# A change to a kernel

A Trainium2 kernel in raw Bass. Each change is traced through the code before it is run; then its result is given, and at the end why.

## The inputs

From the reference program:

~~~python
D_MODEL = 1024
BATCH = 1
SEQ = 512
DEPTH = 1
DEC_BATCH = 8
DEC_SEQ = 1
PAST_LEN = 2048
PAGE_SIZE = 128
HEAD_DIM = 64
MIX_WIDTH = D_MODEL
SGU_GROUPS = (MIX_WIDTH // 2) // HEAD_DIM
ATT_HEADS = (MIX_WIDTH // 2) // HEAD_DIM
SGU_WIDTH = SGU_GROUPS * HEAD_DIM
ATT_WIDTH = ATT_HEADS * HEAD_DIM
PROJ_COLS = 2 * SGU_WIDTH + 3 * ATT_WIDTH
CHUNK = 128
BLOCK = 128
DILATED_PATTERNS = ((128, 1), (512, 4), (2048, 16))
MAX_WINDOW = 2048
ROPE_THETA = 10000.0
N_EXPERT_GROUPS = 4
EXPERTS_PER_GROUP = 8
N_EXPERTS = N_EXPERT_GROUPS * EXPERTS_PER_GROUP
EXPERT_TOP_K = 2
D_EXPERT = 128
EPS = 1e-6
kernel_name = "hybrid_sgu_dilated_attn_hmoe_step"
_drawn_inputs = setup_inputs
def setup_inputs(seed: int = 0) -> dict:
    key = jax.random.key(seed)
    ks = jax.random.split(key, 20)
    f32 = jnp.float32
    nrm = lambda k, shape, scale: jax.random.normal(k, shape, f32) * scale
    buf = min(MAX_WINDOW, PAST_LEN)
    return {
        "x_prompt": nrm(ks[0], (BATCH, SEQ, D_MODEL), 1.0),
        "x_sample": nrm(ks[1], (DEC_BATCH, DEC_SEQ, D_MODEL), 1.0),
        "cache_win_k": nrm(ks[2], (DEPTH, DEC_BATCH, buf, ATT_HEADS, HEAD_DIM), 1.0),
        "cache_win_v": nrm(ks[3], (DEPTH, DEC_BATCH, buf, ATT_HEADS, HEAD_DIM), 1.0),
        "ln1_g": 1.0 + nrm(ks[4], (DEPTH, D_MODEL), 0.02),
        "w_in": nrm(ks[5], (DEPTH, D_MODEL, PROJ_COLS), D_MODEL ** -0.5),
        "sgu_norm_g": 1.0 + nrm(ks[6], (DEPTH, SGU_GROUPS, HEAD_DIM), 0.02),
        "sgu_w": nrm(ks[7], (DEPTH, SGU_GROUPS, CHUNK, CHUNK), CHUNK ** -0.5),
        "sgu_b": 1.0 + nrm(ks[8], (DEPTH, SGU_GROUPS, CHUNK), 0.02),
        "w_out": nrm(ks[9], (DEPTH, MIX_WIDTH, D_MODEL), MIX_WIDTH ** -0.5),
        "ln2_g": 1.0 + nrm(ks[10], (DEPTH, D_MODEL), 0.02),
        "w_router_group": nrm(ks[11], (DEPTH, D_MODEL, N_EXPERT_GROUPS), D_MODEL ** -0.5),
        "b_router_group": nrm(ks[12], (DEPTH, N_EXPERT_GROUPS), 0.01),
        "w_router_expert": nrm(ks[13], (DEPTH, D_MODEL, N_EXPERTS), D_MODEL ** -0.5),
        "b_router_expert": nrm(ks[14], (DEPTH, N_EXPERTS), 0.01),
        "w_gate": nrm(ks[15], (DEPTH, N_EXPERTS, D_MODEL, D_EXPERT), D_MODEL ** -0.5),
        "w_up": nrm(ks[16], (DEPTH, N_EXPERTS, D_MODEL, D_EXPERT), D_MODEL ** -0.5),
        "w_down": nrm(ks[17], (DEPTH, N_EXPERTS, D_EXPERT, D_MODEL), D_EXPERT ** -0.5),
        "lnf_g": 1.0 + nrm(ks[18], (D_MODEL,), 0.02),
    }
def setup_inputs(seed=0):
    import zlib
    import numpy as np
    out = dict(_drawn_inputs(seed))
    spreads = {}
    factors = {'sgu_norm_g': 2.786, 'ln2_g': 2.704, 'b_router_expert': 5.683, 'lnf_g': 2.908}
    for name, (base, spread) in spreads.items():
        noise = np.random.default_rng([zlib.crc32(name.encode()), seed]).standard_normal(out[name].shape)
        drawn = base * np.exp(spread * noise) if base else spread * noise
        out[name] = __import__('jax').numpy.asarray(drawn.astype(out[name].dtype))
    for name, factor in factors.items():
        out[name] = (out[name] * factor).astype(out[name].dtype)
    return out
~~~

## The kernel

This version passes the check below. Parts that the changes do not touch are left out, as marked.

~~~python
from contextlib import ExitStack
import numpy as np
import concourse.bass as bass
from concourse import mybir
F32 = mybir.dt.float32
I32 = mybir.dt.int32
F16 = mybir.dt.float16
ALU = mybir.AluOpType
ACT = mybir.ActivationFunctionType
AX = mybir.AxisListType.X
P = 128
D = 1024
KD = D // P
SEQ = 512
NS = 8
NT = SEQ // P + 1
HEADS, HD = 8, 64
W = HEADS * HD
PAST = 2048
DILATIONS = (1, 4, 16)
NPAT = len(DILATIONS)
NG, EPG = 4, 8
NE = NG * EPG
FE = 128
CAP = 64
# ... lines 26 to 31 stand in the diff
NEG = -1e30
H_UP, W_UP = 16.0, 64.0
UNDO = 1.0 / (H_UP * W_UP)
# ... lines 35 to 40 left out
C_ROPE = C_MASK + 4 * P
C_LTRI = C_ROPE + 2 * NT * HD
C_IOTA = C_LTRI + P
C_M100 = C_IOTA + TOTAL
C_ECODE = C_M100 + EPG
C_VAL = C_ECODE + NE
# ... lines 47 to 53 left out
def constants():
# ... lines 55 to 65 left out
    for t in range(NT):
        pos = (t * P + r if t < NT - 1 else np.full(P, PAST)).astype(np.float32)
        ang = (pos[:, None] * inv[None, :]).astype(np.float32).astype(np.float64)
        at = C_ROPE + t * HD
# ... lines 70 to 76 left out
    for k in range(2):
        for t in range(NT):
            at = C_VAL + 2 * (k * NT + t)
# ... lines 80 to 82 left out
    for part in range(2):
# ... lines 84 to 97 left out
GROUP_AT = {"u": 0, "va": W, "q": 2 * W, "k": 3 * W, "v": 4 * W}
W_ORDER = ["q", "k", "va", "v", "u"]
# ... lines 100 to 106 left out
TURN_BANK = [n % 2 for n in range(TURNS.index(("sgu", 0)))] + [1] * (NT - 1)
# ... lines 108 to 137 left out
def build(nc, x_prompt, x_sample, cache_k, cache_v, ln1_g, w_in, sgu_g, sgu_wt, sgu_w, sgu_bt, sgu_b,
# ... lines 139 to 141 left out
    q_dram = nc.dram_tensor("sample_q", (NS, W), F32, kind="Internal").ap()
    y2_dram = nc.dram_tensor("expert_rows", (2 * ROWS, D), F32, kind="Internal").ap()
    with ExitStack() as ctx:
        def sb(name, shape, dt=F32):
            return ctx.enter_context(nc.sbuf_tensor(name, shape, dt))
        def sem(name):
            return ctx.enter_context(nc.semaphore(name))
# ... lines 149 to 159 stand in the diff
        ltri = sb("ltri", [P, P])
        iota = sb("iota", [P, TOTAL])
        small = sb("small", [P, EPG + NE + 4 * NT + HEADS + NS + NS * HEADS + 1])
        sT = sb("sT", [P, NPAT, NS * HEADS])
        wr = sb("wr", [P, KD, NG + NE])
        rbias = sb("rbias", [P, NG + NE])
        negm = sb("negm", [P, 32])
        den = sb("den", [P, 32])
        stat = sb("stat", [P, 72])
        epsc = sb("epsc", [P, 1])
        flag = sb("flag", [P, 1], I32)
        def cut(base, at, *shape):
            n = int(np.prod(shape))
            v = base[:, at:at + n]
            if len(shape) == 2:
                return v.rearrange("p (a b) -> p a b", a=shape[0])
# ... lines 176 to 181 stand in the diff
        val = small[:, o:o + 4 * NT].rearrange("p (a v) -> p a v", v=2)
        o += 4 * NT
        hm2, bind2 = small[:, o:o + HEADS], small[:, o + HEADS:o + HEADS + NS]
# ... lines 185 to 187 left out
        qT = cut(big, 0, 4, SEQ)
        kT = cut(big, 2048, 4, SEQ)
        mask = cut(big, 4096, 512)
        qn = cut(big, 4608, 2, W)
        qs = cut(big, 5632, W)
        kn = cut(big, 6144, NT, W)
        vn = cut(big, 8704, NT, W)
# ... lines 195 to 198 left out
        diag = cut(big, 13312, NS * HEADS)[0:NS * HEADS]
        own = cut(big, 13376, NS * HEADS)[0:NS]
        vsplit = big[:, 13440:14976].bitcast(F16).rearrange("p (s a n) -> p s a n", s=2, a=NPAT)
        attT = big[:, 15872:17920].bitcast(F16).rearrange("p (a c n) -> p a c n", a=2, c=4)
        sqt = cut(big, 17920, W)
        hbuf = cut(big, 15872, 2, D)
        vv = cut(big, 18432, NT, W)
        uu = cut(big, 20992, NT, W)
        cos = cut(big, 23552, NT, HD)
        sin = cut(big, 23552 + NT * HD, NT, HD)
        bcol = cut(big, 24192, HEADS)
        w00 = cut(big, 24200, HEADS)[0:NS]
        b0 = cut(big, 24208, HEADS)[0:NS]
# ... lines 212 to 230 stand in the diff
        qb = cut(att, 3072, 2, 512)
        rtmp = cut(att, 0, W)
        vr = cut(vring, 0, 2, NPAT, W)
        h2n = cut(vring, 0, 2, D)
        wt = h2T
        gvb = gv[:, 0:W]
        sall = gv[0:NS * HEADS, 0:NPAT * P + 1]
        at = [0]
        def route(*shape):
            n = int(np.prod(shape))
            v = cut(att, at[0], *shape)
# ... lines 242 to 247 stand in the diff
        gpick = route(NT, NG)
        gidx = route(NT)
        lmul = route(NT, NE)
        sel = route(NT, EPG)
        sel2 = route(NT, EPG)
        pickt = route(NT, EPG)
        m12 = route(2, NT)
# ... lines 255 to 274 stand in the diff
        x_in = [sem(f"x_in{t}") for t in range(NT)]
        gain_in = sem("gain_in")
        ident_in, rope_in, mask_in, consts_in, gv_in, wt_in, wt_mask = [
            sem(n) for n in ("ident_in", "rope_in", "mask_in", "consts_in", "gv_in", "wt_in", "wt_masked")]
        w_loaded = [[sem(f"w_piece{i}_in_{place}") for i in range(PIECES)] for place in "ab"]
        kq_in = [sem(f"keys_and_q_in{i}") for i in range(2)]
        q_stored = sem("q_stored")
        v_in = [sem(f"v_in{i}") for i in range(2)]
        squares, h_ready = sem("squares"), sem("h_ready")
        tp_ready, tp_free_a, tp_free_d = sem("tp_ready"), sem("tp_free_scalar"), sem("tp_free_vector")
        turn_high, w_high, w_split, fin_high = sem("turn_high"), sem("w_high"), sem("w_split"), sem("fin_high")
        va_sum, va_root = sem("va_sum"), sem("va_root")
        acc_ready, free_d, free_a = sem("acc_ready"), sem("acc_free_vector"), sem("acc_free_scalar")
        q_ready, k_ready = sem("q_ready"), sem("k_ready")
        s_ready, masked_s, exp_done, p_scaled, p_turned, pt_copied, pv_done, att_high, att_low = [
            sem(n) for n in ("s_ready", "masked_s", "exp_done", "p_scaled", "p_turned", "pt_copied", "pv_done",
                             "att_high", "att_low")]
        ones_set, eps_set, rooted = sem("ones_set"), sem("eps_set"), sem("rooted")
        prods, sums = sem("prods"), sem("sums")
        self_s, st_ready, sall_ready, sexp, sp_ready, stb_ready, ptm_zeroed, ptm_ready, sample_pv, heads_masked, fin_ready, fin_copied, v_high, v_split = [
            sem(n) for n in ("self_s", "st_ready", "sall_ready", "sexp", "sp_ready", "stb_ready", "ptm_zeroed", "ptm_ready",
                             "sample_pv", "heads_masked", "fin_ready", "fin_copied", "v_high", "v_split")]
        va_ready, sgu_s_ready = sem("va_ready"), sem("sgu_s_ready")
        sq2, h2_ready, r_done = sem("sq2"), sem("h2_ready"), sem("router_done")
        h2w = [sem(f"h2_written{t}") for t in range(NT)]
        dv, dv_more = sem("vector_step"), sem("vector_step_more_rounds")
        gexp_in, gexp, eexp_in, eexp = sem("gexp_in"), sem("gexp"), sem("eexp_in"), sem("eexp")
# ... lines 302 to 316 stand in the diff
        xs = x_sample.rearrange("b a d -> (b a) d")
        w_in_v = w_in.rearrange("a (k p) n -> (a p) k n", p=P)
        w_out_v = w_out.rearrange("a (k p) n -> (a p) k n", p=P)
        gate_v = [w[0].rearrange("e (p k) f -> p e (k f)", k=KD) for w in (w_gate, w_up)]
        down_v = w_down[0].rearrange("e p n -> p e n")
# ... lines 322 to 327 left out
        def left(eng, unit):
            scalar, count = evacuated(UNIT[unit])
            eng.wait_ge(free_a if scalar else free_d, count)
# ... lines 331 to 341 stand in the diff
            sp.dma_start(x[:, 0, :], xp[0]).then_inc(x_in[0], 16)
            sp.dma_start(x[:, 1, :], xp[1]).then_inc(x_in[1], 16)
            def load_w(n):
                if n == 4:
                    sp.wait_ge(self_s, 1)
                    sp.wait_ge(tp_ready, TURN[("k", NT - 2)] + 1)
                    sp.wait_ge(out_k, 32)
                elif n >= 1:
                    sp.wait_ge(w_split, PIECES * n)
                if n < 5:
                    at = GROUP_AT[W_ORDER[n]]
                    src = w_in_v[:, :, at:at + W]
# ... lines 354 to 357 left out
            def load_k(b):
                if b >= 2:
                    sp.wait_ge(prods, b - 1)
# ... lines 361 to 383 left out
            sp.dma_start(iota[:, :], const[:, C_IOTA:C_IOTA + TOTAL]).then_inc(consts_in, 16)
# ... lines 385 to 411 left out
                load_v(b)
            sp.wait_ge(masked_s, len(TASKS))
            sp.wait_ge(s_ready, len(TASKS))
# ... lines 415 to 422 stand in the diff
            sp.wait_ge(tp_ready, TURN[("sgu", NT - 1)] + 1)
            sp.wait_ge(out_k, 32)
# ... lines 425 to 463 stand in the diff
                for k in range(2):
                    at = k * ROWS + t * P
                    sp.dma_start(rows[0:n, t, k], y2_dram[at:at + n, :]).then_inc(rows_in[t], 16)
            for i, t in enumerate(LAST_ORDER):
                sp.wait_ge(y_ready, i + 1)
                sp.dma_start(yp[t] if t < NT - 1 else ys, x[0:rows_of(t), t, :]).then_inc(y_out, 16)
            sp.wait_ge(y_out, 16 * NT)
        @block.gpsimd
        def _(pool):
# ... lines 473 to 476 left out
            for b in range(NS):
                if b == 3:
                    pool.wait_ge(k_ready, NT)
                    pool.dma_start(kp, kn[:, 0:4, :]).then_inc(out_k, 16)
                    pool.dma_start(k_sample.rearrange("a b t h d -> (a b t) (h d)"), kn[0:NS, 4, :]).then_inc(out_k, 16)
# ... lines 482 to 484 left out
                nc.gpsimd.tensor_tensor(
                    prod[:, :, :], kring[:, b % 2],
                    qb[:, b % 2, :].unsqueeze(1).to_broadcast([P, NPAT, W]), ALU.mult).then_inc(prods, 1)
            pool.wait_ge(prods, NS)
# ... lines 489 to 493 left out
            pool.dma_start(sgu_v_sample.rearrange("a b t h d -> (a b t) (h d)"), vn[0:NS, 4, :]).then_inc(out_s, 16)
            left(pool, ("v", NT - 1))
            pool.dma_start(vp, vv[:, 0:4, :]).then_inc(out_v, 16)
            pool.dma_start(v_sample.rearrange("a b t h d -> (a b t) (h d)"), vv[0:NS, 4, :]).then_inc(out_v, 16)
            for t in range(NT):
                pool.wait_ge(h2_ready, t + 1)
                pool.dma_start(h2_dram[t * P:t * P + rows_of(t), :], h2n[0:rows_of(t), t % 2, :]).then_inc(h2w[t], 16)
# ... lines 501 to 503 left out
            for t in range(NT):
                pool.wait_ge(h2w[t], 16)
            pool.wait_ge(tab_ready, 1)
            def gather(n, b, first=False):
                if not first:
                    pool.wait_ge(turned, n - 1)
                nc.gpsimd.tensor_copy(idxg[:, b:b + 1], tab[:, bass.ds(n, 1)]).then_inc(gidx_copied, 1)
                pool.wait_ge(gidx_copied, n + 1)
                nc.gpsimd.indirect_dma_start(
                    out=xg[:, b, :], out_offset=None, in_=h2_dram,
# ... lines 514 to 547 stand in the diff
        def _(act):
            act.dma_start(gain[:, :], ln1_g.partition_broadcast(P)).then_inc(gain_in, 16)
            act.dma_start(ident[:, :], const[:, C_IDENT:C_IDENT + P]).then_inc(ident_in, 16)
            def turn(unit, dst):
# ... lines 552 to 554 left out
                src = tp[TURN_BANK[n]][:, 0:4 * m].rearrange("p (c m) -> p c m", c=4)
                nc.scalar.activation(dst, src, ACT.Copy).then_inc(tp_free_a, 1)
            def turn_split(unit, dst):
# ... lines 558 to 561 left out
                nc.scalar.activation(dst, src, ACT.Copy, scale=H_UP).then_inc(turn_high, 1)
            def split_high(n, i):
# ... lines 564 to 566 left out
                nc.scalar.activation(wg[:, n % 2, 0, 2 * i:2 * i + 2, :], pieces(n)[i], ACT.Copy,
                                     scale=W_UP).then_inc(w_high, 1)
# ... lines 569 to 602 left out
            def copy_unit(unit, dst):
                n = UNIT[unit]
                act.wait_ge(acc_ready, n + 1)
                nc.scalar.activation(dst, acc[n % 2][0:dst.shape[0], 0:W], ACT.Copy, scale=UNDO).then_inc(free_a, 1)
# ... lines 607 to 609 left out
            def va(t):
# ... lines 611 to 616 left out
                nc.scalar.activation(sqt[0:rows], z, ACT.Square, scale=UNDO * HD ** -0.5).then_inc(free_a, 1)
# ... lines 618 to 631 left out
            def copy_pt(n):
# ... lines 633 to 636 left out
                nc.scalar.activation(pt_sb[:, n % 2, 0:width], ptb[:, 0:width], ACT.Copy).then_inc(pt_copied, 1)
            def high_v(b):
# ... lines 639 to 643 left out
                nc.scalar.activation(vsplit[:, 0], vr[:, b % 2], ACT.Copy, scale=V_UP).then_inc(v_high, 1)
            def high_att(t):
                act.wait_ge(pv_done, 4 * (t + 1))
                nc.scalar.activation(attT[:, 0, :, cols(t)], ovb[:, :].rearrange("p (c m) -> p c m", c=4), ACT.Copy,
                                     scale=H_UP).then_inc(att_high, 1)
# ... lines 649 to 674 left out
            nc.scalar.activation(hT[:, 0, 4:8, cols(NT - 1)], fin.rearrange("p (c b) -> p c b", c=4),
                                 ACT.Copy, scale=H_UP * UNDO_PV).then_inc(fin_high, 1)
# ... lines 677 to 681 left out
            def square2(t):
# ... lines 683 to 685 left out
                if t >= 2:
                    act.wait_ge(h2w[t - 2], 16)
# ... lines 688 to 691 left out
            def turn_h2(t):
                if t >= 1:
                    act.wait_ge(r_done, t)
                else:
                    act.wait_ge(acc_ready, UNIT[("mix", 3)] + 1)
                for c in range(2):
                    turn(("h2", 2 * t + c), h2T[:, 4 * c:4 * c + 4, 0:rows_of(t)])
            for t in range(NT):
                square2(t)
                turn_h2(t)
            act.wait_ge(gexp_in, 1)
# ... lines 703 to 769 stand in the diff
                nc.scalar.activation(hflat[0:n, 0:D], x[0:n, t, :], ACT.Square, scale=D ** -0.5,
                                     accum_out=stat[0:n, 24 + t:25 + t]).then_inc(sq3, 1)
                root(sq3, i + 1, stat[0:n, 24 + t:25 + t])
        @block.vector
        def _(dve):
# ... lines 775 to 780 left out
            def low(unit, dst):
# ... lines 782 to 785 left out
                V.scalar_tensor_tensor(out=dst[:, 1], in0=src, scalar=H_UP, in1=dst[:, 0],
                                       op0=ALU.mult, op1=ALU.subtract).then_inc(tp_free_d, 1)
# ... lines 788 to 792 left out
            def split_low(n, i):
                dve.wait_ge(w_high, PIECES * n + i + 1)
                V.scalar_tensor_tensor(out=wg[:, n % 2, 1, 2 * i:2 * i + 2, :], in0=pieces(n)[i], scalar=W_UP,
                                       in1=wg[:, n % 2, 0, 2 * i:2 * i + 2, :],
                                       op0=ALU.mult, op1=ALU.subtract).then_inc(w_split, 1)
# ... lines 798 to 804 left out
            def rope(kind, t):
# ... lines 806 to 811 left out
                half = HD // 2
# ... lines 813 to 819 left out
                V.tensor_tensor(t3[:, :, half:HD], z[:, :, 0:half], tb(sin, half, HD), ALU.mult).then_inc(free_d, 1)
# ... lines 821 to 823 left out
            def sum_prod(b):
                dve.wait_ge(prods, b + 1)
# ... lines 826 to 872 left out
            def low_att(t):
                dve.wait_ge(att_high, t + 1)
                V.scalar_tensor_tensor(out=attT[:, 1, :, cols(t)], in0=ovb[:, :].rearrange("p (c m) -> p c m", c=4),
                                       scalar=H_UP, in1=attT[:, 0, :, cols(t)],
                                       op0=ALU.mult, op1=ALU.subtract).then_inc(att_low, 1)
# ... lines 878 to 913 left out
            def sample_probs():
# ... lines 915 to 917 left out
                dve.wait_ge(prods, NS)
                V.tensor_scalar(diag, ident[0:R, 0:R], sall[:, NPAT * P:], None, ALU.mult).then_inc(sp_ready, 1)
            def sample_columns():
# ... lines 921 to 930 left out
                V.tensor_scalar(own, tp[1][0:NS, NPAT * R:(NPAT + 1) * R], P_UP * V_UP, None, ALU.mult).then_inc(ptm_ready, 1)
            def mix(j):
                u = UNIT[("mix", j)]
                dve.wait_ge(acc_ready, u + 1)
                for g in range(2):
                    cols_ = slice((2 * j + g) * HD, (2 * j + g + 1) * HD)
                    src = acc[u % 2][:, g * 256:(g + 1) * 256].rearrange("p (t n) -> p t n", t=4)
                    last = V.scalar_tensor_tensor(out=uu[:, 0:4, cols_], in0=src,
                                                  scalar=bcol[:, 2 * j + g:2 * j + g + 1], in1=uu[:, 0:4, cols_],
                                                  op0=ALU.add, op1=ALU.mult)
                last.then_inc(free_d, 1)
# ... lines 942 to 946 left out
            for n in range(len(TASKS)):
# ... lines 948 to 960 left out
                for b in VALUE_AFTER.get(n, []):
                    dve.wait_ge(v_high, b + 1)
                    V.scalar_tensor_tensor(out=vsplit[:, 1], in0=vr[:, b % 2], scalar=V_UP, in1=vsplit[:, 0],
                                           op0=ALU.mult, op1=ALU.subtract).then_inc(v_split, 1)
# ... lines 965 to 981 left out
            V.tensor_tensor(h8(masked), h8(tp[0][:, :]), g8(hm2), ALU.mult).then_inc(heads_masked, 1)
            low_att(NT - 2)
            dve.wait_ge(fin_high, 1)
            V.scalar_tensor_tensor(out=hT[:, 1, 4:8, cols(NT - 1)], in0=fin.rearrange("p (c b) -> p c b", c=4),
                                   scalar=H_UP * UNDO_PV, in1=hT[:, 0, 4:8, cols(NT - 1)],
                                   op0=ALU.mult, op1=ALU.subtract).then_inc(fin_copied, 1)
# ... lines 988 to 1019 left out
            dve.wait_ge(r_done, NT)
# ... lines 1021 to 1025 left out
            V.tensor_tensor(ge, L4, over_t(gmax, NG), ALU.subtract).then_inc(gexp_in, 1)
# ... lines 1027 to 1044 left out
            V.tensor_tensor(ex, m12[:, 1, :], m12[:, 0, :], ALU.subtract).then_inc(eexp_in, 1)
# ... lines 1046 to 1074 left out
            dve.wait_ge(h2w[NT - 1], 16)
            dve.wait_ge(h2w[NT - 2], 16)
            V.tensor_tensor(onehot_p, over_r(iota[:, 0:P], 2 * NT), over_t(r1, P), ALU.is_equal)
            def tables(part, a, b, bank, chain):
# ... lines 1079 to 1087 left out
                dve.wait_ge(tabs, part + 1)
                src = bank[:, 0:2 * m].rearrange("p (v n) -> p v n", v=2)
                tt = tabtmp[:, 0:2 * m].rearrange("p (v n) -> p v n", v=2)
                step(V.tensor_scalar(tt, src, 0.0, FAR, ALU.is_equal, ALU.mult), chain)
                dst = tab.rearrange("p (v n) -> p v n", v=2)[:, :, a:b]
                V.scalar_tensor_tensor(out=dst, in0=src, scalar=-1.0, in1=tt, op0=ALU.add, op1=ALU.add).then_inc(tab_ready, 1)
            tables(0, 0, PAIRS, tp[0], dv)
# ... lines 1095 to 1141 stand in the diff
                n = rows_of(t)
                xt = x[0:n, t, :]
                dve.wait_ge(rows_in[t], 32)
                step(V.scalar_tensor_tensor(out=xt, in0=rows[0:n, t, 0], scalar=gates[0:n, 0, t:t + 1], in1=xt,
                                            op0=ALU.mult, op1=ALU.add))
                V.scalar_tensor_tensor(out=xt, in0=rows[0:n, t, 1], scalar=gates[0:n, 1, t:t + 1], in1=xt,
# ... lines 1148 to 1162 left out
        def _(pe):
            T = nc.tensor
            def turns(unit, parts):
                n = TURN[unit]
                bank = TURN_BANK[n]
                if bank in TURN_BANK[:n]:
                    before = n - 1 - TURN_BANK[:n][::-1].index(bank)
                    wait_turned_out(pe, TURNS[before])
# ... lines 1171 to 1249 left out
            def turn_scores():
# ... lines 1251 to 1255 left out
                T.matmul(tp[0][0:R, 384:392], bindT, stat[0:NS, 32:40], start=True, stop=True).then_inc(st_ready, 1)
            def turn_probs():
# ... lines 1258 to 1260 left out
                T.matmul(tp[1][0:NS, NPAT * R:(NPAT + 1) * R], bind, diag, start=True, stop=True).then_inc(stb_ready, 1)
            def sample_values(b, p_):
# ... lines 1263 to 1267 left out
                first, last = b + p_ == 0, b == NS - 1 and p_ == NPAT - 1
# ... lines 1269 to 1318 left out
            def router(t):
# ... lines 1320 to 1324 left out
                ins.then_inc(r_done, 1)
# ... lines 1326 to 1329 left out
            def project_out(t, half):
# ... lines 1331 to 1333 left out
                pe.wait_ge(w_split, PIECES * (6 + half))
# ... lines 1335 to 1370 left out
            def table_sums(part, a, b):
                m = b - a
                pe.wait_ge(onehots, part + 1)
                for kt in range(2 * NT):
                    n = rows_of(kt % NT)
                    ins = T.matmul(tp[part][:, 0:2 * m], onehot_p[0:n, kt, :], val_q[part][0:n, kt, :, :],
                                   start=kt == 0, stop=kt == 2 * NT - 1)
                ins.then_inc(tabs, 1)
            for t in range(NT):
                ins = T.matmul(acc[1][:, 256:256 + NE], ones[:, :], M[:, t, :], start=t == 0, stop=t == NT - 1)
            ins.then_inc(cnt_ready, 1)
            wait_turned_out(pe, ("h2", 2 * NT - 1))
            table_sums(0, 0, PAIRS)
            def turn_x(n, b):
                pe.wait_ge(x_landed[b], gathered(n, b))
# ... lines 1386 to 1452 stand in the diff
    a = {k: np.asarray(v) for k, v in inputs.items()}
    sgu_w = a["sgu_w"][0]
    feeds = {
# ... lines 1456 to 1460 left out
        "sgu_bt": a["sgu_b"][0].T, "sgu_b0": a["sgu_b"][0, :, 0],
        "w_out": a["w_out"], "ln2_g": a["ln2_g"].reshape(-1),
        "w_router": np.concatenate([a["w_router_group"][0], a["w_router_expert"][0]], 1).reshape(P, KD, NG + NE),
# ... lines 1464 to 1482 left out
~~~

## The check

Each version is built for the chip and then run in the instruction-level simulator with its race detector on. The run must end, and the outputs must be finite and agree with the reference within bounds. A version can fail by a data race, a semaphore race, a deadlock, NaN or inf, wrong values, a read of memory that it has not written, or a refusal by the build. The simulator fills memory that was never written with NaN and refuses most reads of bytes that still belong to an earlier tile.

## Change 1, to the kernel above

~~~diff
--- before.py
+++ after.py
@@ -26,6 +26,7 @@
 PAIRS = NE // 2
 ROUNDS = -(-(SEQ + NS) // CAP)
 TOTAL = ROUNDS * PAIRS
+SLOTS = 6
 ROWS = SEQ + NS
 EPS = 1e-6
 SCALE = HD ** -0.5
@@ -149,11 +150,8 @@
         x = sb("x", [P, NT, D])
         hflat = sb("tokens_split", [P, KD * (SEQ + NS)])
         wflat = sb("weights_split", [P, 2 * KD * W])
-        att = sb("att", [P, 4096])
-        vring = sb("vring", [P, 3072])
-        h2T = sb("h2T", [P, KD, P])
+        mid = sb("middle", [P, 4096 + 3072 + KD * P + 512])
         gain = sb("gain", [P, D])
-        gv = sb("gv", [P, 512])
         big = sb("big", [P, 4 * 6144])
         ident = sb("ident", [P, P])
         ones = sb("ones", [P, P])
@@ -176,6 +174,8 @@
             if len(shape) == 3:
                 return v.rearrange("p (a b c) -> p a b c", a=shape[0], b=shape[1])
             return v
+        att, vring = mid[:, 0:4096], mid[:, 4096:7168]
+        h2T, gv = cut(mid, 7168, KD, P), mid[:, 8192:8704]
         m100 = small[:, 0:EPG]
         ecode = small[:, EPG:EPG + NE]
         o = EPG + NE
@@ -212,19 +212,16 @@
         ew = big[:, :].rearrange("p (s m e n) -> p s m e n", s=4, m=3, e=2)
         hT = hflat[:, :].bitcast(F16).rearrange("p (a k n) -> p a k n", a=2, k=KD)
         wg = wflat[:, :].bitcast(F16).rearrange("p (s a k n) -> p s a k n", s=2, a=2, k=KD)
-        pieces_a = [cut(vring, 1024 * i, 2, W) for i in range(3)] + [cut(h2T[:, :, :].rearrange("p k n -> p (k n)"), 0, 2, W)]
+        pieces_a = [cut(vring, 1024 * i, 2, W) for i in range(3)] + [cut(mid, 7168, 2, W)]
         pieces_b = [cut(big, 4608 + 1024 * i, 2, W) for i in range(PIECES)]
         def pieces(n):
             return pieces_a if n < 4 else pieces_b
         once = wflat[:, 0:6144].rearrange("p (m e n) -> p m e n", m=3, e=2)
-        places = [ew[:, slot] for slot in range(4)] + [once]
+        sixth = mid[:, 2048:8192].rearrange("p (m e n) -> p m e n", m=3, e=2)
+        places = [ew[:, slot] for slot in range(4)] + [once, sixth]
         yrow = cut(wflat, 6144, 2, D)
         xg = cut(hflat, 0, 2, D)
-        xsplit = hflat[:, 2048:4096].bitcast(F16).rearrange("p (b k a c) -> p b k a c", b=2, k=KD, a=2)
-        sg = cut(vring, 2048, 2, 2 * CAP)
-        hid = cut(vring, 2304, 2, 2 * CAP)
-        idxg = vring[:, 2560:2562].bitcast(I32)
-        idxs = vring[:, 2562:2564].bitcast(I32)
+        xT = cut(hflat, 2048, 2, KD, P)
         s_sb = cut(att, 0, 2, 512)
         p_sb = cut(att, 1024, 2, 512)
         pt_sb = cut(att, 2048, 2, 512)
@@ -242,6 +239,10 @@
             at[0] += n
             return v
         onehot_p = route(NT * P).bitcast(F16).rearrange("p (a b) -> p a b", a=2 * NT)
+        r4, gates, table = route(2 * NT), route(2, NT), route(2 * TOTAL)
+        sg, hid, hidT = route(2, FE), route(2, P), route(2, P)
+        idxg, idxs = route(2).bitcast(I32), route(2).bitcast(I32)
+        assert at[0] <= 2048
         L = route(NT, NG + NE)
         gmax, gsum, gp = route(NT), route(NT), route(NT)
         ge = route(NT, NG)
@@ -255,20 +256,16 @@
         i12 = route(2, NT)
         o12 = route(2 * NT, EPG)
         ex = route(NT)
-        gates = route(2, NT)
         O = route(2, NT, NE)
         M = route(NT, NE)
         X = route(NT, NE)
         OX = route(2 * NT, NE)
-        rk, rm, r1, r2, r3, r4, rk2, rk3 = [route(2 * NT) for _ in range(8)]
-        table = route(2 * TOTAL)
-        tabtmp = route(2 * PAIRS * (ROUNDS - 1))
-        assert at[0] <= 3072
-        esplit = [v.bitcast(F16).rearrange("p (a k f) -> p a k f", a=2, k=KD) for v in (
-            att[:, 3072:4096], h2T[:, :, :].rearrange("p k n -> p (k n)"), vring[:, 0:1024], vring[:, 1024:2048])]
+        rk, rm, r1, r2, r3, rk2, rk3 = [route(2 * NT) for _ in range(7)]
+        assert at[0] <= 4096
+        tabtmp = wflat[:, 7680:7680 + 2 * PAIRS * (ROUNDS - 1)]
         tab = table.bitcast(I32)
-        val_q = [cut(vring[:, 2564:3072].bitcast(F16), 0, 2 * NT, 2, PAIRS),
-                 cut(vring[:, :].bitcast(F16), 0, 2 * NT, 2, TOTAL - PAIRS)]
+        val_q = [cut(gv[:, :].bitcast(F16), 0, 2 * NT, 2, PAIRS),
+                 cut(wflat[:, 6144:7680].bitcast(F16), 0, 2 * NT, 2, TOTAL - PAIRS)]
         banks = [ctx.enter_context(nc.psum_tensor(f"bank{i}", [P, 512], F32)) for i in range(8)]
         acc, tp, sbk, ptb, ovb = banks[0:2], banks[2:4], banks[4:6], banks[6], banks[7]
         fin = ptb[:, 512 - 4 * NS:512]
@@ -302,15 +299,15 @@
         picks, ranks, onehots, tabs, tab_ready, flag_ready, cnt_ready = [
             sem(n) for n in ("picks", "ranks", "onehots", "tabs", "tab_ready", "flag_ready", "cnt_ready")]
         zeroed = sem("zeroed")
-        gu_in = [[sem(f"{m}_in{i}") for i in range(5)] for m in ("gate", "up")]
-        down_in = [sem(f"down_in{i}") for i in range(5)]
+        gu_in = [sem(f"gate_up_in{i}") for i in range(SLOTS)]
+        down_in = [sem(f"down_in{i}") for i in range(SLOTS)]
         gidx_copied, sidx_copied = sem("gidx_copied"), sem("sidx_copied")
         x_landed = [sem(f"x_landed{i}") for i in range(2)]
         y_landed = [sem(f"y_landed{i}") for i in range(2)]
-        e_high, e_split, x_high = sem("expert_high"), sem("expert_split"), sem("x_high")
-        turned, x_split, gu_parts, silu_done, hid_done, down_done, y_copied = [
-            sem(n) for n in ("turned", "x_split", "gate_up_parts", "silu_done", "hid_done", "down_done", "y_copied")]
-        rows_ready, out_k, out_v, out_s, y_out = sem("rows_ready"), sem("out_k"), sem("out_v"), sem("out_s"), sem("y_out")
+        turned, xt_a, xt_d, gu_done, silu_done, hid_done, hid_turned, hid_copied, down_done, y_a, y_d = [
+            sem(n) for n in ("turned", "x_copied_scalar", "x_copied_vector", "gate_up_done", "silu_done", "hid_done",
+                             "hid_turned", "hid_copied", "down_done", "y_copied_scalar", "y_copied_vector")]
+        out_k, out_v, out_s, y_out = sem("out_k"), sem("out_v"), sem("out_s"), sem("y_out")
         rows_in = [sem(f"rows_in{t}") for t in range(NT)]
         mixed, sq3, y_ready = sem("mixed"), sem("sq3"), sem("y_ready")
         xp = x_prompt.rearrange("a (t p) d -> (a t) p d", p=P)
@@ -331,11 +328,10 @@
         def wait_turned_out(eng, unit):
             split, count = turned_out(TURN[unit])
             eng.wait_ge(tp_free_d if split else tp_free_a, count)
-        def gate_up_loads(sp, slot, pair):
-            for m in range(2):
-                sp.dma_start(places[slot][:, m], gate_v[m][:, bass.ds(pair, 2), :]).then_inc(gu_in[m][slot], 16)
-        def down_load(sp, slot, pair):
-            sp.dma_start(places[slot][:, 2], down_v[:, bass.ds(pair, 2), :]).then_inc(down_in[slot], 16)
+        def gate_up_load(sp, j, m):
+            sp.dma_start(places[j % SLOTS][:, m], gate_v[m][:, 2 * j:2 * j + 2, :]).then_inc(gu_in[j % SLOTS], 16)
+        def down_load(sp, j):
+            sp.dma_start(places[j % SLOTS][:, 2], down_v[:, 2 * j:2 * j + 2, :]).then_inc(down_in[j % SLOTS], 16)
         block = ctx.enter_context(nc.Block())
         @block.sync
         def _(sp):
@@ -415,8 +411,11 @@
             sp.wait_ge(self_s, 1)
             sp.wait_ge(prods, NS)
             sp.wait_ge(w_split, 7 * PIECES)
-            gate_up_loads(sp, 0, 0)
-            down_load(sp, 0, 0)
+            def whole(j):
+                gate_up_load(sp, j, 0)
+                gate_up_load(sp, j, 1)
+                down_load(sp, j)
+            whole(0)
             sp.wait_ge(sums, NS)
             sp.wait_ge(acc_ready, UNIT[("mix", 3)] + 1)
             sp.wait_ge(sgu_s_ready, 1)
@@ -425,39 +424,39 @@
             sp.wait_ge(out_s, 16)
             sp.wait_ge(fin_ready, 1)
             sp.wait_ge(h2w[0], 16)
-            gate_up_loads(sp, 1, 2)
-            down_load(sp, 1, 2)
+            whole(1)
             sp.wait_ge(out_v, 32)
             sp.wait_ge(h2w[1], 16)
-            gate_up_loads(sp, 3, 6)
-            down_load(sp, 3, 6)
+            whole(3)
             sp.wait_ge(acc_ready, UNIT[("out", 2 * NT - 1)] + 1)
-            gate_up_loads(sp, 2, 4)
-            down_load(sp, 2, 4)
-            gate_up_loads(sp, 4, 8)
-            down_load(sp, 4, 8)
-            for n in range(5, PAIRS):
-                used = n - 4 if n < 9 else n - 3
-                before = (n - 2) % 4
-                if n > 5:
-                    sp.wait_ge(gu_in[1][before], weights(n - 1, before))
-                sp.wait_ge(e_split, 4 * used)
-                gate_up_loads(sp, (n - 1) % 4, 2 * n)
-                if n > 5:
-                    sp.wait_ge(down_in[before], weights(n - 1, before))
-                sp.wait_ge(down_done, used)
-                down_load(sp, (n - 1) % 4, 2 * n)
+            whole(2)
+            whole(4)
+            for t in range(NT):
+                sp.wait_ge(h2w[t], 16)
+            sp.wait_ge(r_done, NT)
+            gate_up_load(sp, 5, 1)
+            down_load(sp, 5)
+            sp.wait_ge(tab_ready, 1)
+            gate_up_load(sp, 5, 0)
+            def reload(base, j):
+                n, gone = base + j, last_use(j)
+                sp.wait_ge(gu_done, n - (gone - 1))
+                gate_up_load(sp, j, 0)
+                gate_up_load(sp, j, 1)
+                sp.wait_ge(down_done, n - (gone - 1))
+                down_load(sp, j)
+            for j in range(SLOTS, PAIRS):
+                reload(0, j)
             sp.wait_ge(flag_ready, 1)
             more = sp.value_load(flag[0:1, 0:1], min_val=0, max_val=1)
             with sp.If(more > 0):
-                with sp.Fori(PAIRS, TOTAL - PAIRS + 1, PAIRS) as r:
-                    with sp.Fori(0, PAIRS - 3, 4) as i:
-                        for j in range(4):
-                            sp.wait_ge(e_split, (r + i + (j - 3)) * 4)
-                            gate_up_loads(sp, (j + 3) % 4, i * 2 + 2 * j)
-                            sp.wait_ge(down_done, r + i + (j - 3))
-                            down_load(sp, (j + 3) % 4, i * 2 + 2 * j)
-            sp.wait_ge(rows_ready, 1)
+                with sp.Fori(PAIRS, TOTAL - PAIRS + 1, PAIRS) as base:
+                    for j in range(PAIRS):
+                        reload(base, j)
+                for b in range(2):
+                    sp.wait_ge(y_landed[b], 8 * TOTAL)
+            for b in range(2):
+                sp.wait_ge(y_landed[b], 8 * PAIRS)
             rows = big[:, 0:2 * NT * D].rearrange("p (t k n) -> p t k n", t=NT, k=2)
             for t in LAST_ORDER:
                 n = rows_of(t)
@@ -514,34 +513,32 @@
                     in_offset=bass.IndirectOffsetOnAxis(ap=idxg[:, b:b + 1], axis=0),
                     bounds_check=n + (ROWS - 1), oob_is_err=False).then_inc(x_landed[b], 16)
             def scatter(n, b):
-                pool.wait_ge(y_copied, n + 1)
                 nc.gpsimd.tensor_copy(idxs[:, b:b + 1], tab[:, bass.ds(n + TOTAL, 1)]).then_inc(sidx_copied, 1)
                 pool.wait_ge(sidx_copied, n + 1)
+                pool.wait_ge(y_a, n + 1)
+                pool.wait_ge(y_d, n + 1)
                 nc.gpsimd.indirect_dma_start(
                     out=y2_dram, out_offset=bass.IndirectOffsetOnAxis(ap=idxs[:, b:b + 1], axis=0),
                     in_=yrow[:, b, :], in_offset=None,
                     bounds_check=n + (2 * ROWS - 1), oob_is_err=False).then_inc(y_landed[b], 16)
-            def work(first, last):
-                gather(first, 0, first == 0)
-                gather(first + 1, 1, first == 0)
-                gather(first + 2, 0)
-                with pool.Fori(first, last - 7, 4) as i:
-                    for j in range(4):
-                        gather(i + (j + 3), (j + 1) % 2)
-                        scatter(i + j, j % 2)
-                for n in range(last - 4, last):
-                    if n + 3 < last:
-                        gather(n + 3, (n + 1) % 2)
-                    scatter(n, n % 2)
+            def work(base):
+                for j in range(4):
+                    gather(base + j, j % 2, isinstance(base, int) and j < 2)
+                for j in range(PAIRS):
+                    if j + 4 < PAIRS:
+                        gather(base + (j + 4), j % 2)
+                    if j >= 2 or not isinstance(base, int):
+                        pool.wait_ge(y_landed[j % 2], base * 8 + 16 * (j // 2))
+                    scatter(base + j, j % 2)
                 for b in range(2):
-                    pool.wait_ge(y_landed[b], 8 * last)
-            work(0, PAIRS)
+                    pool.wait_ge(y_landed[b], base * 8 + 8 * PAIRS)
+            work(0)
             pool.wait_ge(flag_ready, 1)
             more = pool.value_load(flag[0:1, 0:1], min_val=0, max_val=1)
             with pool.If(more > 0):
                 pool.wait_ge(tab_ready, 2)
-                work(PAIRS, TOTAL)
-            pool.drain().then_inc(rows_ready, 1)
+                with pool.Fori(PAIRS, TOTAL - PAIRS + 1, PAIRS) as base:
+                    work(base)
             for s_, n_ in ((out_k, 32), (out_v, 32), (out_s, 16)):
                 pool.wait_ge(s_, n_)
         @block.scalar
@@ -703,67 +700,39 @@
             nc.scalar.activation(ge, ge, ACT.Exp).then_inc(gexp, 1)
             act.wait_ge(eexp_in, 1)
             nc.scalar.activation(ex, ex, ACT.Exp).then_inc(eexp, 1)
-            def high_e(n, slot, q):
-                act.wait_ge(gu_in[q // 2][slot], weights(n, slot))
-                if not isinstance(n, int) or n > 0:
-                    act.wait_ge(gu_parts, n * 4 + (q - 3))
-                nc.scalar.activation(esplit[q][:, 0], places[slot][:, q // 2, q % 2, :].rearrange("p (k f) -> p k f", k=KD),
-                                     ACT.Copy, scale=W_UP).then_inc(e_high, 1)
-            act.wait_ge(prods, NS)
-            high_e(0, 0, 0)
-            act.wait_ge(r_done, NT)
-            high_e(0, 0, 1)
-            for t in range(NT):
-                act.wait_ge(h2w[t], 16)
-            high_e(0, 0, 2)
-            high_e(0, 0, 3)
             act.wait_ge(h2_ready, NT)
             act.dma_start(gain[:, :], lnf_g.partition_broadcast(P)).then_inc(gain_in, 16)
-            def high_x(n, b):
+            def copy_x(n, b):
                 act.wait_ge(turned, n + 1)
-                for c in range(2):
-                    last = nc.scalar.activation(xsplit[:, b, 4 * c:4 * c + 4, 0, :], sbk[c][:, :].rearrange("p (k c) -> p k c", k=4),
-                                                ACT.Copy, scale=H_UP)
-                last.then_inc(x_high, 1)
+                nc.scalar.activation(xT[:, b, 0:4, :], sbk[0][:, :].rearrange("p (k c) -> p k c", k=4),
+                                     ACT.Copy).then_inc(xt_a, 1)
             def silu(n, b):
-                act.wait_ge(gu_parts, n * 4 + 2)
-                nc.scalar.activation(sg[:, b], ptb[:, 0:2 * CAP], ACT.Silu, scale=UNDO).then_inc(silu_done, 1)
+                act.wait_ge(gu_done, n + 1)
+                nc.scalar.activation(sg[:, b], (ptb, ovb)[b][:, 0:FE], ACT.Silu).then_inc(silu_done, 1)
+            def copy_hidden(n, b):
+                act.wait_ge(hid_turned, n + 1)
+                nc.scalar.activation(hidT[:, b], (ptb, ovb)[b][:, 2 * FE:2 * FE + P], ACT.Copy).then_inc(hid_copied, 1)
             def copy_y(n, b, first=False):
                 act.wait_ge(down_done, n + 1)
                 if not first:
                     act.wait_ge(y_landed[b], scattered(n, b))
-                for half in range(2):
-                    last = nc.scalar.activation(yrow[:, b, half * 512:(half + 1) * 512], (acc, tp)[b][half][:, :], ACT.Copy)
-                last.then_inc(y_copied, 1)
-            def middle(n, b, slot, first=False):
-                high_e(n + 1, slot, 0)
-                silu(n, b)
-                high_x(n + 1, 1 - b)
-                high_e(n + 1, slot, 1)
-                copy_y(n, b, first)
-                high_e(n + 1, slot, 2)
-                high_e(n + 1, slot, 3)
-            def work(first, last):
-                if first > 0:
-                    act.wait_ge(tabs, 2)
-                    for q in range(4):
-                        high_e(first, (first - 1) % 4, q)
-                high_x(first, 0)
-                if first == 0:
-                    for n in range(4):
-                        middle(n, n % 2, n + 1, n < 2)
-                with act.Fori(4 if first == 0 else first, last - 7, 4) as i:
-                    for j in range(4):
-                        middle(i + j, j % 2, j)
-                for n in range(last - 4, last - 1):
-                    middle(n, n % 2, n % 4)
-                silu(last - 1, 1)
-                copy_y(last - 1, 1)
-            work(0, PAIRS)
+                nc.scalar.activation(yrow[:, b, 0:512], (acc, tp)[b][0][:, :], ACT.Copy).then_inc(y_a, 1)
+            def work(base):
+                copy_x(base, 0)
+                for j in range(PAIRS):
+                    silu(base + j, j % 2)
+                    if j + 1 < PAIRS:
+                        copy_x(base + (j + 1), (j + 1) % 2)
+                    if j >= 1:
+                        copy_y(base + (j - 1), (j - 1) % 2, isinstance(base, int) and j <= 2)
+                    copy_hidden(base + j, j % 2)
+                copy_y(base + (PAIRS - 1), 1)
+            work(0)
             act.wait_ge(flag_ready, 1)
             more = act.value_load(flag[0:1, 0:1], min_val=0, max_val=1)
             with act.If(more > 0):
-                work(PAIRS, TOTAL)
+                with act.Fori(PAIRS, TOTAL - PAIRS + 1, PAIRS) as base:
+                    work(base)
             for i, t in enumerate(LAST_ORDER):
                 n = rows_of(t)
                 act.wait_ge(mixed, i + 1)
@@ -1095,47 +1064,34 @@
             dve.wait_ge(cnt_ready, 1)
             step(V.tensor_reduce(rk[:, 0:1], acc[1][:, 256:256 + NE], AX, ALU.max))
             V.tensor_scalar(flag[:, :], rk[:, 0:1], float(CAP), None, ALU.is_gt).then_inc(flag_ready, 1)
-            def low_e(n, slot, q):
-                dve.wait_ge(e_high, n * 4 + (q + 1))
-                V.scalar_tensor_tensor(out=esplit[q][:, 1], in0=places[slot][:, q // 2, q % 2, :].rearrange("p (k f) -> p k f", k=KD),
-                                       scalar=W_UP, in1=esplit[q][:, 0], op0=ALU.mult, op1=ALU.subtract).then_inc(e_split, 1)
-            def low_x(n, b):
-                dve.wait_ge(x_high, n + 1)
-                for c in range(2):
-                    last = V.scalar_tensor_tensor(out=xsplit[:, b, 4 * c:4 * c + 4, 1, :],
-                                                  in0=sbk[c][:, :].rearrange("p (k c) -> p k c", k=4), scalar=H_UP,
-                                                  in1=xsplit[:, b, 4 * c:4 * c + 4, 0, :], op0=ALU.mult, op1=ALU.subtract)
-                last.then_inc(x_split, 1)
+            def copy_x(n, b):
+                dve.wait_ge(turned, n + 1)
+                V.tensor_copy(xT[:, b, 4:8, :], sbk[1][:, :].rearrange("p (k c) -> p k c", k=4)).then_inc(xt_d, 1)
             def hidden(n, b):
-                dve.wait_ge(gu_parts, n * 4 + 4)
                 dve.wait_ge(silu_done, n + 1)
-                V.scalar_tensor_tensor(out=hid[:, b], in0=ovb[:, 0:2 * CAP], scalar=UNDO, in1=sg[:, b],
-                                       op0=ALU.mult, op1=ALU.mult).then_inc(hid_done, 1)
-            def middle(n, b, slot):
-                low_e(n + 1, slot, 0)
-                hidden(n, b)
-                low_x(n + 1, 1 - b)
-                for q in range(1, 4):
-                    low_e(n + 1, slot, q)
-            def work(first, last):
-                for q in range(4):
-                    low_e(first, 0 if first == 0 else (first - 1) % 4, q)
-                low_x(first, 0)
-                if first == 0:
-                    for n in range(4):
-                        middle(n, n % 2, n + 1)
-                with dve.Fori(4 if first == 0 else first, last - 7, 4) as i:
-                    for j in range(4):
-                        middle(i + j, j % 2, j)
-                for n in range(last - 4, last - 1):
-                    middle(n, n % 2, n % 4)
-                hidden(last - 1, 1)
-            work(0, PAIRS)
+                V.tensor_tensor(hid[:, b], (ptb, ovb)[b][:, FE:2 * FE], sg[:, b], ALU.mult).then_inc(hid_done, 1)
+            def copy_y(n, b, first=False):
+                dve.wait_ge(down_done, n + 1)
+                if not first:
+                    dve.wait_ge(y_landed[b], scattered(n, b))
+                V.tensor_copy(yrow[:, b, 512:1024], (acc, tp)[b][1][:, :]).then_inc(y_d, 1)
+            def work(base):
+                copy_x(base, 0)
+                for j in range(PAIRS):
+                    hidden(base + j, j % 2)
+                    if j + 1 < PAIRS:
+                        copy_x(base + (j + 1), (j + 1) % 2)
+                    if j >= 1:
+                        copy_y(base + (j - 1), (j - 1) % 2, isinstance(base, int) and j <= 2)
+                copy_y(base + (PAIRS - 1), 1)
+            work(0)
             more = dve.value_load(flag[0:1, 0:1], min_val=0, max_val=1)
             with dve.If(more > 0):
-                dve.wait_ge(gu_parts, 4 * PAIRS)
+                for b in range(2):
+                    dve.wait_ge(y_landed[b], 8 * PAIRS)
                 tables(1, PAIRS, TOTAL, tp[1], dv_more)
-                work(PAIRS, TOTAL)
+                with dve.Fori(PAIRS, TOTAL - PAIRS + 1, PAIRS) as base:
+                    work(base)
             rows = big[:, 0:2 * NT * D].rearrange("p (t k n) -> p t k n", t=NT, k=2)
             dve.wait_ge(gain_in, 48)
             def add_rows(t):
@@ -1386,67 +1342,60 @@
                 for k in range(KD):
                     ins = T.transpose(sbk[k // 4][:, (k % 4) * P:(k % 4 + 1) * P], xg[:, b, k * P:(k + 1) * P], ident[:, :])
                 ins.then_inc(turned, 1)
-            def gate_up(n, b):
-                pe.wait_ge(x_split, n + 1)
-                for q in range(4):
-                    pe.wait_ge(e_split, n * 4 + (q + 1))
-                    e = q % 2
-                    for k in range(KD):
-                        for part, high_low in ((0, 0), (0, 1), (1, 0)):
-                            ins = T.matmul((ptb, ovb)[q // 2][:, e * CAP:(e + 1) * CAP], esplit[q][:, part, k, :],
-                                           xsplit[:, b, k, high_low, e * CAP:(e + 1) * CAP],
-                                           start=k + part + high_low == 0, stop=k == KD - 1 and part == 1)
-                    ins.then_inc(gu_parts, 1)
-            def down(n, j, b, first=False):
+            def gate_up(base, j):
+                n, b, slot = base + j, j % 2, j % SLOTS
+                pe.wait_ge(xt_a, n + 1)
+                pe.wait_ge(xt_d, n + 1)
+                pe.wait_ge(gu_in[slot], base * (2 * LOADS[slot]) + 32 * (j // SLOTS + 1))
+                for k in range(KD):
+                    for e in range(2):
+                        ins = T.matmul((ptb, ovb)[b][e * CAP:(e + 1) * CAP, 0:2 * FE], xT[:, b, k, e * CAP:(e + 1) * CAP],
+                                       places[slot][:, 0:2, e, k * FE:(k + 1) * FE], start=k == 0, stop=k == KD - 1)
+                ins.then_inc(gu_done, 1)
+            def turn_hidden(n, b):
                 pe.wait_ge(hid_done, n + 1)
-                pe.wait_ge(down_in[j], weights(n, j))
-                if not first:
-                    pe.wait_ge(y_copied, n - 1)
-                for e in range(2):
-                    for half in range(2):
-                        ins = T.matmul((acc, tp)[b][half][e * CAP:(e + 1) * CAP, :], hid[:, b, e * CAP:(e + 1) * CAP],
-                                       places[j][:, 2, e, half * 512:(half + 1) * 512], start=True, stop=True)
+                T.transpose((ptb, ovb)[b][:, 2 * FE:2 * FE + P], hid[:, b], ident[:, :]).then_inc(hid_turned, 1)
+            def down(base, j):
+                n, b, slot = base + j, j % 2, j % SLOTS
+                pe.wait_ge(hid_copied, n + 1)
+                pe.wait_ge(down_in[slot], base * LOADS[slot] + 16 * (j // SLOTS + 1))
+                if j >= 2 or not isinstance(base, int):
+                    pe.wait_ge(y_a, n - 1)
+                    pe.wait_ge(y_d, n - 1)
+                for half in range(2):
+                    for e in range(2):
+                        ins = T.matmul((acc, tp)[b][half][e * CAP:(e + 1) * CAP, :], hidT[:, b, e * CAP:(e + 1) * CAP],
+                                       places[slot][:, 2, e, half * 512:(half + 1) * 512], start=True, stop=True)
                 ins.then_inc(down_done, 1)
-            def work(first, last):
-                turn_x(first, 0)
-                start = first
-                if first == 0:
-                    start = 5
-                    for n in range(start):
-                        gate_up(n, n % 2)
-                        turn_x(n + 1, (n + 1) % 2)
-                        if n == 0:
-                            pe.wait_ge(flag_ready, 1)
-                            pe.wait_ge(tab_ready, 1)
-                        down(n, n, n % 2, n < 2)
-                rest = (last - start - 1) % 4 + 1
-                with pe.Fori(start, last - rest - 3, 4) as i:
-                    for j in range(4):
-                        slot, b = (start + j - 1) % 4, (start + j) % 2
-                        gate_up(i + j, b)
-                        turn_x(i + (j + 1), 1 - b)
-                        down(i + j, slot, b)
-                for n in range(last - rest, last):
-                    slot, b = (n - 1) % 4, n % 2
-                    gate_up(n, b)
-                    if n + 1 < last:
-                        turn_x(n + 1, 1 - b)
-                    down(n, slot, b)
-            work(0, PAIRS)
+            def work(base):
+                turn_x(base, 0)
+                for j in range(PAIRS):
+                    gate_up(base, j)
+                    if j + 1 < PAIRS:
+                        turn_x(base + (j + 1), (j + 1) % 2)
+                    if j >= 1:
+                        down(base, j - 1)
+                    if isinstance(base, int) and j == 0:
+                        pe.wait_ge(flag_ready, 1)
+                        pe.wait_ge(tab_ready, 1)
+                    turn_hidden(base + j, j % 2)
+                down(base, PAIRS - 1)
+            work(0)
             more = pe.value_load(flag[0:1, 0:1], min_val=0, max_val=1)
             with pe.If(more > 0):
-                pe.wait_ge(y_copied, PAIRS)
+                pe.wait_ge(y_a, PAIRS)
+                pe.wait_ge(y_d, PAIRS)
                 table_sums(1, PAIRS, TOTAL)
                 pe.wait_ge(tab_ready, 2)
-                work(PAIRS, TOTAL)
+                with pe.Fori(PAIRS, TOTAL - PAIRS + 1, PAIRS) as base:
+                    work(base)
 def scattered(n, b):
     return (n - b) * 8
 def gathered(n, b):
     return (n - b) * 8 + 16
-def weights(n, j):
-    if isinstance(n, int) and n < 5:
-        return 16
-    return (n - (j + 1)) * 4 + 16
+LOADS = [len(range(slot, PAIRS, SLOTS)) for slot in range(SLOTS)]
+def last_use(j):
+    return SLOTS if j >= SLOTS else j + PAIRS - range(j, PAIRS, SLOTS)[-1]
 def kernel(**inputs):
     import concourse.bacc as bacc
     from concourse.bass_utils import run_bass_kernel_spmd
~~~

### Trace

1. The diff, in order:
- `SLOTS = 6` is new; TOTAL = ROUNDS * PAIRS = 9 * 16 = 144.
- `att`, `vring`, `h2T` and `gv` become views of one `mid` tensor: 0:4096, 4096:7168, 7168:8192, 8192:8704.
- `pieces_a[3]` becomes `cut(mid, 7168, ...)`. A sixth weight place is `mid[:, 2048:8192]`. `xT` replaces `xsplit`, and `esplit` goes.
- Router scratch: `r4, gates, table, sg, hid, hidT, idxg, idxs` move first, under an assert of 2048; the rest follows up to 4096. `tabtmp` goes to wflat 7680 and `val_q` to gv and wflat.
- Semaphores: `gu_in` and `down_in` have six entries; the split semaphores are replaced by `xt_a/xt_d`, `hid_turned`, `hid_copied`, `y_a/y_d`.
- SP: loads by slot, `reload`, and waits on `y_landed` in place of `rows_ready`.
- Pool, ACT, DVE and PE: `work(base)` is unrolled over 16 pairs, with fp32 matmuls and a turned hidden.

2. Space. 4096 + 3072 + 1024 + 512 columns equals the four old tensors, so SBUF does not grow. `tabtmp` is 2*16*8 = 256 columns, 7680:7936 of 8192. `val_q[1]` needs 10*2*128 = 2560 halves of the 3072 in wflat 6144:7680, and `val_q[0]` needs 320 of 1024. All fit.

3. Addresses of the router scratch in `att`, which is `mid` from 0. onehot_p 0:640, r4 to 650, gates to 660, table to 948, sg to 1204, hid to 1460, hidT to 1716, idxg and idxs to 1720; the first assert holds. Then L to 1900, gmax/gsum/gp to 1915, ge to 1935, gpick to 1955, gidx to 1960, lmul to 2120, sel, sel2 and pickt to 2240, m12 to 2250, i12 to 2260, o12 to 2340, ex to 2345, O to 2665, M to 2825, X to 2985, OX to 3305, and `rk` at 3305:3315. The last of the seven ends at 3375, so the 4096 assert holds.

4. The sixth place by matrix: m=0 is mid 2048:4096, m=1 is 4096:6144, m=2 is 6144:8192. So m=0 lies over lmul's tail through rk3, m=1 over `h2n` (vring 0:2048), and m=2 over vring's tail and h2T.

5. Are m=1 and m=2 safe? SP waits for every `h2w[t]` and for `r_done` NT before `gate_up_load(sp, 5, 1)` and `down_load(sp, 5)`. The DMAs reading h2n have landed, and the router matmuls that read h2T are finished; the ACT copies into h2T come before those matmuls. `val_q[0]` has left vring. These two loads are covered.

6. Is m=0 safe? Its only added gate is `sp.wait_ge(tab_ready, 1)`. PE's count matmuls read M (2665:2825), but they are issued before `table_sums(0, 0, PAIRS)`. TensorE matmuls complete in program order by the Trainium skill's TensorE page, and `tab_ready` follows `tabs`. M is therefore finished with. The DVE work up to `tables(0, ...)` is also before that increment.

7. What does DVE do after `tables(0, 0, PAIRS, tp[0], dv)`? It runs `dve.wait_ge(cnt_ready, 1)`, then `step(V.tensor_reduce(rk[:, 0:1], acc[1][:, 256:256 + NE], AX, ALU.max))`, then `V.tensor_scalar(flag[:, :], rk[:, 0:1], ...)` with `flag_ready`. The increment of `tab_ready` hangs on the last instruction inside `tables`, so the write and read of rk come after it. `rk[:, 0:1]` is column 3305, inside 2048:4096 (m=0, e=1, column 233 of 1024).

8. Does any other wait stand between? SP's sequence is `sp.wait_ge(tab_ready, 1)` and immediately `gate_up_load(sp, 5, 0)`. `flag_ready` is awaited by SP only later, after the reload loop. DVE takes no wait on `gu_in[5]` before the reduce; it waits on `cnt_ready`, which PE raised before the tables. Nothing orders the DMA write of column 3305 with the DVE write, nor with the DVE read for the flag. In the old layout rk lay in att below column 3072, where no weight load went; the sixth place creates this overlap.

9. Consequence either way: if the DVE write lands after the DMA, one gate column holds a count; if the DMA lands between reduce and compare, the flag compares a weight. The usual timing, with DMA latency near two microseconds, may give right values, but the accesses remain unordered on every schedule.

10. Slots and counts elsewhere. LOADS is [3,3,3,3,2,2]. PE at j=6 wants gu_in[0] >= 64; SP's reload(0, 6) has gone = 6 and waits gu_done >= 1, matching pair 0's finish. Slot 5's first use wants 32, which is two loads of 16. With base 16 and j=0, gone = 0+16-12 = 4, so gu_done >= 13, the completion of pair 12, slot 0's last user. At j=5, gone = 5+16-11 = 10, so the wait is base - 4 = 12, the completion of pair 11. These close.

11. Pair pipeline. `gather(2)` waits `turned` 1. `scatter(2, 0)` runs after y_landed[0] >= 16, and `copy_y(2, 0)` waits 16. `down` at j=2 waits y_a and y_d >= 1, which follow the copies of pair 0. `turn_x(1)` refills sbk after `gate_up(0)` waited on `xt_a` and `xt_d`, so both halves have been read. The hidden transpose waits `hid_done` and writes columns 256:384 of ptb or ovb, after the DVE and ACT reads of that bank. `gate_up(base, 2)` reuses ptb after `down(0)` waited `hid_copied`. `down` reads a hidT copied under `hid_copied`.

12. Column groups: `e * CAP` puts outputs at partitions 0 and 64, different quadrants, so each e's start clears only its own bits. First use of tp[0] by `down(1)` is behind `tab_ready`, and acc[1] by `down(0)` is behind `flag_ready`. The final y_landed waits, 8*16 = 128, are eight scatters of 16. No deadlock appears.

13. Weighing: the build has no visible obstacle and the counts fit. The fault of steps 7 and 8 is present on every schedule: the slot-5 gate load is released by `tab_ready`, while DVE still has rk to write and read inside its destination. The race detector should report a data race first, ahead of any wrong value.

Verdict before the run: it fails with a data race (chance of passing: 5 in 100).

### Result

The version failed with a data race.

~~~text
RaceCondition: Single-core race (core 0)
WRITE(middle) without proper synchronization with prior op WRITE(middle) which is DVE instruction #373, but this WRITE is only synchronized with DVE instructions through #372. The current op is SDMA packets on HWDGE queue of SP (qSPDynamicHW) engines 0,1,2,3,4,5,6,7,8,9,10,11,12,13,14,15 (#120 on engine 0).
Prior Instruction I-2744 : DVE TensorReduce wait:S[cnt_ready]>=1 out=[dt.float32@middle_set+3305:[[8704, 128], [1, 1]]] in=[dt.float32@bank1_set+256:[[512, 128], [1, 32]]] op=AluOpType.max axis=AxisListType.X  update:S[vector_step]++1
Current Instruction I-218 :  SP DMACopy wait:S[tab_ready]>=1 out=[dt.float32@middle_set+2048:[[8704, 128], [1024, 2], [1, 1024]]] in=[dt.float32@in_w_gate_set+1310720:[[1024, 128], [131072, 2], [1, 1024]]] queue=qSPDynamicHW mode=Copy oob_is_err=True cce_op=AluOpType.bypass single_packet=False ant_dge_precooked=True  update:S[gate_up_in5]+=16
~~~

## Trying a fix

Steps 7 and 8 found this fault. `gate_up_load(sp, 5, 0)`, released by `tab_ready`, writes middle from 2048, over column 3305, where DVE instruction #373 writes `rk`; SP is ordered only through #372. The repair needs a wait covering both the reduce and the flag comparison: `flag_ready`.

~~~diff
--- before.py
+++ after.py
@@ -437,5 +437,5 @@
             gate_up_load(sp, 5, 1)
             down_load(sp, 5)
-            sp.wait_ge(tab_ready, 1)
+            sp.wait_ge(flag_ready, 1)
             gate_up_load(sp, 5, 0)
             def reload(base, j):
~~~

`flag_ready` rises when the comparison has read `rk`, after the reduce and after the table work, and DVE reached it behind `cnt_ready`, so M is also finished. None of this needs slot 5, so no wait cycle appears, and the later SP wait is already met. No count or space total changes. The remaining risk is a second overlap in left-out lines, such as the extra-round tables or the moved `val_q`, which this race hid. Chance of passing: 77 in 100.

The patched version passed the check.

The pass confirms that a wait on `flag_ready` orders the slot-5 gate load after both the reduce and the compare. It does not show whether the extra rounds ran, and the patched version was not run on a chip. The patch cures the fault. It gives up the overlap of that load with those two instructions. The later SP wait on `flag_ready` stays and is redundant. Placing `rk` among the scratch below 2048 would also remove this overlap; that version was not run.

## Why change 1 failed

The Trainium skill's overview says engines run in parallel, synchronise only through semaphores, and that unsynchronised access to the same memory is a real hazard. That rule decides the case.

Before the change `rk` stood in `att` below column 3072, where no weight load went.

A chip is exposed too: a late reduce leaves a count among the gate weights, or a weight reaches the compare. How often either would happen was not measured.

The trace in hindsight. Steps 7 and 8 decided it: they compute the column and show that SP waits for nothing later before the load. Recounted: `rk` at 3305, column 233 of the e=1 half, LOADS [3,3,3,3,2,2], and the reload waits 1, 13 and 12 all hold. Step 5 leans on left-out router lines for who reads `h2T`. Step 9's guess about usual timing is not run. The pass of the patched version bears out, in the simulator, steps 5 and 10 to 12, because it keeps those lines; whether the extra rounds ran is not shown. It does not test step 6's claim that `tab_ready` alone covers `M`, because `flag_ready`, which follows `cnt_ready`, now gates that load; step 6 rests on the order of the matmuls.

To carry over. When the destination of a load is laid over scratch and the load is gated on a semaphore, list every access to that scratch, by any engine or DMA, that the wait does not order before the load, such as a late reduce into a reused temporary. Compare its columns with the range of the destination.
